# A change to a kernel

A Trainium2 kernel in raw Bass. Each change is traced through the code before it is run; then its result is given, and at the end why.

## The inputs

From the reference program:

~~~python
D_MODEL = 1024
BATCH = 1
SEQ = 128
DEPTH = 2
DEC_BATCH = 1
DEC_SEQ = 128
PAST_LEN = 128
GRID_W = 64
CONV_CH = 512
CONV_TAPS = 3
NA_HEADS = 8
HEAD_DIM = 64
NA_WIDTH = NA_HEADS * HEAD_DIM
WIN_ROWS = 8
WIN_COLS = 16
COL_BAND = 2 * WIN_COLS
MIX_WIDTH = CONV_CH + NA_WIDTH
SPLITS = (CONV_CH, 2 * CONV_CH, 3 * CONV_CH, 3 * CONV_CH + NA_WIDTH, 3 * CONV_CH + 2 * NA_WIDTH)
IN_WIDTH = 3 * CONV_CH + 3 * NA_WIDTH
FOURIER_GROUPS = 4
FFN_DENSE = 2816
N_EXPERTS = 8
TOP_K = 2
FFN_EXPERT = 3584
N_EVEN = (DEPTH + 1) // 2
N_ODD = DEPTH // 2
RMS_EPS = 1e-6
NEG_INF = -1e30
kernel_name = 'hybrid_diffusion_prefix_trunk_step'
_drawn_inputs = setup_inputs
def setup_inputs(seed: int = 0) -> dict:
    key = jax.random.key(seed)
    ks = jax.random.split(key, 24)
    nrm = jax.random.normal
    f32 = jnp.float32
    D = D_MODEL
    return {
        'x_prompt': nrm(ks[0], (BATCH, SEQ, D), f32),
        'x_sample': nrm(ks[1], (DEC_BATCH, DEC_SEQ, D), f32),
        'c': nrm(ks[2], (DEC_BATCH, D), f32),
        'cache_k': nrm(ks[3], (DEC_BATCH, N_EVEN, NA_HEADS, PAST_LEN, HEAD_DIM), f32),
        'cache_v': nrm(ks[4], (DEC_BATCH, N_EVEN, NA_HEADS, PAST_LEN, HEAD_DIM), f32),
        'c_ctx': nrm(ks[5], (D,), f32),
        'ada_w': nrm(ks[6], (DEPTH, D, 6 * D), f32) * (0.5 * D ** -0.5),
        'ada_b': nrm(ks[7], (DEPTH, 6 * D), f32) * 0.02,
        'norm1_g': 1.0 + 0.02 * nrm(ks[8], (DEPTH, D), f32),
        'norm2_g': 1.0 + 0.02 * nrm(ks[9], (DEPTH, D), f32),
        'w_in': nrm(ks[10], (N_EVEN, D, IN_WIDTH), f32) * D ** -0.5,
        'conv_w': nrm(ks[11], (N_EVEN, CONV_TAPS, CONV_CH), f32) * CONV_TAPS ** -0.5,
        'rpb': nrm(ks[12], (N_EVEN, NA_HEADS, 2 * WIN_ROWS - 1, 2 * WIN_COLS - 1), f32) * 0.1,
        'w_out': nrm(ks[13], (N_EVEN, MIX_WIDTH, D), f32) * MIX_WIDTH ** -0.5,
        'ffn_w1': nrm(ks[14], (N_EVEN, D, FFN_DENSE), f32) * D ** -0.5,
        'ffn_w3': nrm(ks[15], (N_EVEN, D, FFN_DENSE), f32) * D ** -0.5,
        'ffn_w2': nrm(ks[16], (N_EVEN, FFN_DENSE, D), f32) * FFN_DENSE ** -0.5,
        'fourier_w': nrm(ks[17], (N_ODD, D, D), f32) * D ** -0.5,
        'router_w': nrm(ks[18], (N_ODD, D, N_EXPERTS), f32) * D ** -0.5,
        'router_b': nrm(ks[19], (N_ODD, N_EXPERTS), f32) * 0.01,
        'moe_w1': nrm(ks[20], (N_ODD, N_EXPERTS, D, FFN_EXPERT), f32) * D ** -0.5,
        'moe_w3': nrm(ks[21], (N_ODD, N_EXPERTS, D, FFN_EXPERT), f32) * D ** -0.5,
        'moe_w2': nrm(ks[22], (N_ODD, N_EXPERTS, FFN_EXPERT, D), f32) * FFN_EXPERT ** -0.5,
        'final_g': 1.0 + 0.02 * nrm(ks[23], (D,), f32),
    }
def setup_inputs(seed=0):
    import zlib
    import numpy as np
    out = dict(_drawn_inputs(seed))
    spreads = {}
    factors = {'norm1_g': 3.006,
     'norm2_g': 3.89,
     'rpb': 8.0,
     'router_b': 34.416,
     'final_g': 8.403,
     'cache_k': 8.0,
     'cache_v': 8.0}
    for name, (base, spread) in spreads.items():
        noise = np.random.default_rng([zlib.crc32(name.encode()), seed]).standard_normal(out[name].shape)
        drawn = base * np.exp(spread * noise) if base else spread * noise
        out[name] = __import__('jax').numpy.asarray(drawn.astype(out[name].dtype))
    for name, factor in factors.items():
        out[name] = (out[name] * factor).astype(out[name].dtype)
    return out
~~~

## The kernel

This version passes the check below. Parts that the changes do not touch are left out, as marked.

~~~python
from contextlib import ExitStack
import concourse.bass as bass
from concourse import mybir
F32 = mybir.dt.float32
F32R = mybir.dt.float32r
I32 = mybir.dt.int32
U32 = mybir.dt.uint32
ALU = mybir.AluOpType
ACT = mybir.ActivationFunctionType
AX_X = mybir.AxisListType.X
P = 128
D = 1024
KT = D // P
NG = 2
T = NG * P
# ... lines 16 to 26 left out
EXPERTS = 8
# ... lines 28 to 33 left out
COLS = 512
HALF = 2048
RAW = 7
STAGE = 3
AHEAD = STAGE - 1
ROT = 4
FFN_SLICES = -(-FFN // COLS)
# ... lines 41 to 47 stand in the diff
def placed(table):
    at, out = 0, {}
    for name, n in table:
        out[name] = (at, at + n)
        at += n
    return out, at
# ... lines 54 to 56 left out
def dense_plan():
    plan, whole = [], set()
    def by_rows(name, u):
        for half in range(2):
            plan.append((name, slice(half * D // 2, (half + 1) * D // 2), slice(u * COLS, (u + 1) * COLS)))
    def by_cols(name, c, n=COLS // 2):
        plan.append((name, slice(0, D), slice(c, c + n)))
    def ada(l, units, direct=False):
        for u in units:
            by_rows(f"ada{l}", u)
            if direct:
                whole.update((len(plan) - 2, len(plan) - 1))
# ... lines 69 to 110 left out
PLAN, WHOLE = dense_plan()
MOE_PLAN = moe_plan()
N_PRE = len(PLAN)
SPLIT = [n for n in range(N_PRE) if n not in WHOLE]
N_SPLIT = len(SPLIT)
# ... lines 116 to 119 left out
def _build(ctx, nc, ins, outs, consts, dft_consts):
    def sb(name, shape, dt=F32):
        return ctx.enter_context(nc.sbuf_tensor(name, shape, dt))
    def sem(name):
        return ctx.enter_context(nc.semaphore(name))
    raw = sb("raw", [P, RAW, HALF])
    w_hi = sb("w_hi", [P, STAGE, HALF], F32R)
    w_lo = sb("w_lo", [P, STAGE, HALF], F32R)
    xT = sb("xT", [P, KT, T])
# ... lines 129 to 136 left out
    mods = sb("mods", [P, 2, 48, NG])
# ... lines 138 to 150 left out
    def region(*shape, of=arena):
        n = 1
        for s in shape:
            n *= s
        a = of[:, free[0]:free[0] + n]
        free[0] += n
        assert free[0] <= of.shape[1]
        names = "abcd"[:len(shape)]
        if len(shape) > 1:
            a = a.rearrange(f"p ({' '.join(names)}) -> p {' '.join(names)}", **dict(zip(names, shape)))
        return a
    qT, kT = region(4, T), region(4, T)
    v_tok = region(NG, COLS)
    k_tok = region(COLS)
    conv_u, conv_c = region(4, T), region(4, T)
    kc_tok, vc_tok = region(COLS), region(COLS)
    kcT = region(PAIRS, P)
    bias = region(HEADS, P)
    probs, probsT = region(2, 3 * P), region(2, 3 * P)
    free[0] = 2 * 4 * T + NG * COLS + COLS
    ffn_silu, ffn_prod = region(2, T), region(2, T)
    ffn_end = free[0]
    free[0] = 0
    dftn = region(2, KT, T)
# ... lines 175 to 181 stand in the diff
    moe_silu, moe_g = region(2, COLS), region(2, COLS)
    y_slot = region(D)
    free[0] = 0
    h_r = [region(KT, T, of=rnd) for _ in range(2)]
    mix_r = [region(KT, T, of=rnd) for _ in range(2)]
    free[0] = 2 * KT * T
    ffn_r = [region(2, 4, T, of=rnd) for _ in range(2)]
    f_r = h_r
    free[0] = 0
    hg_r = [region(KT, SLOTS, of=rnd) for _ in range(2)]
    gt_r = [region(2, 4, SLOTS, of=rnd) for _ in range(2)]
    def C(name):
        a, b = CONST_AT[name]
        return cst[:, a:b]
# ... lines 196 to 198 left out
    ident, ones, mask, earlier = C("ident"), C("ones"), C("mask"), C("earlier")
    diag = C("diag")[0:BIAS_COLS]
# ... lines 201 to 204 left out
    ROWS = 4
# ... lines 206 to 212 left out
    gap, gap_exp, gate_den = small[:, 64:66], small[:, 66:68], small[:, 68:70]
# ... lines 214 to 216 left out
    chosen = small[:, 112:128].rearrange("p (g e) -> p g e", g=NG)
    gates = small[:, 128:144].rearrange("p (g e) -> p g e", g=NG)
    rank = small[:, 144:160].rearrange("p (g e) -> p g e", g=NG)
    counts = small[:, 160:168]
    most_f = small[:, 168:169]
    ps = ctx.enter_context(nc.psum_tensor("ps", [P, 8, 512], F32))
    raw_full = [sem(f"raw_full{i}") for i in range(RAW)]
    hi_done, lo_done = sem("hi_done"), sem("lo_done")
    part_used = sem("part_used")
    whole_used = sem("whole_used")
    in_vec, in_const, in_x, in_cache, in_small, in_dft = (
        sem(n) for n in ("in_vec", "in_const", "in_x", "in_cache", "in_small", "in_dft"))
    mm_done = sem("mm_done")
    evac_done = sem("evac_done")
    dve_step = sem("dve_step")
    cond_silu, cond_hi, cond_ready = sem("cond_silu"), sem("cond_hi"), sem("cond_ready")
    sq_done = sem("sq_done")
    std_ready = sem("std_ready")
    h_scaled = sem("h_scaled")
    h_ready = sem("h_ready")
    h_round = sem("h_round")
    h_rest = sem("h_rest")
    sc_full, sc_free, mx_ready, exp_done = sem("sc_full"), sem("sc_free"), sem("mx_ready"), sem("exp_done")
    p_ready, pt_full, pt_copied, pv_done = sem("p_ready"), sem("pt_full"), sem("pt_copied"), sem("pv_done")
    up_done, silu_done, g_done, down_done = sem("up_done"), sem("silu_done"), sem("g_done"), sem("down_done")
    tok_full, tok_copied = sem("tok_full"), sem("tok_copied")
# ... lines 243 to 249 stand in the diff
    give_built = sem("give_built")
    give_full, give_copied = sem("give_full"), sem("give_copied")
    hg_full, hg_hi, hg_lo = sem("hg_full"), sem("hg_hi"), sem("hg_lo")
    e_used = sem("e_used")
    e_silu, e_g = sem("e_silu"), sem("e_g")
    e_turned, gt_hi, gt_lo = sem("e_turned"), sem("gt_hi"), sem("gt_lo")
    y_out = sem("y_out")
    e_spread = sem("e_spread")
    acc_added = sem("acc_added")
    moe_added = sem("moe_added")
    y_ready = sem("y_ready")
    out_kv, out_y = sem("out_kv"), sem("out_y")
    CREDIT = STAGE
    def half_view(buf, slot, h):
        name, rows, cols = h
        r, n = (rows.stop - rows.start) // P, cols.stop - cols.start
        return buf[:, slot, 0:r * n].rearrange("p (k n) -> p k n", n=n)
    def moe_half(name, s, half):
        if name == "w2":
            return name, slice(s * COLS + half * 256, s * COLS + half * 256 + 256), slice(0, D)
        return name, slice(half * D // 2, (half + 1) * D // 2), slice(s * COLS, (s + 1) * COLS)
# ... lines 271 to 287 left out
    def _(pe):
# ... lines 289 to 305 left out
        def weights(name):
# ... lines 307 to 311 left out
            pe.wait_ge(lo_done, i + 1)
            raw_free[n] = (lo_done, i + 1)
            return half_view(w_hi, i % STAGE, PLAN[n]), half_view(w_lo, i % STAGE, PLAN[n])
        def whole_weights(name, freed):
# ... lines 316 to 318 left out
            pe.wait_ge(raw_full[n % RAW], 16 * (n // RAW + 1))
# ... lines 320 to 325 left out
        def mm(out, lhsT, rhs, first, last, **kw):
            return pe.matmul(out, lhsT, rhs, start=first, stop=last, **kw)
# ... lines 328 to 351 left out
        def ada_whole(l, u):
            b = bank()
            for part in range(2):
                if part == 0:
                    wholes[0] += 1
                w = whole_weights(f"ada{l}", (mm_done, signals[0] + 1) if part else (whole_used, wholes[0]))
                for k in range(4):
                    last = mm(b[0:NG], cond[:, 4 * part + k, :], w[:, k, :], part == 0 and k == 0, part == 1 and k == 3)
                if part == 0:
                    last.then_inc(whole_used, 1)
            done(last)
            rows_at[l, u] = len(rows_at) % ROWS, turn[0], NG
        def ada_turn(l, *units):
            for u in units:
                slot, written, n = rows_at[l, u]
# ... lines 367 to 372 left out
        def project(name, src, chunk_hook=None, chunk_ready=None, half_hook=None):
            for part in range(2):
                w = weights(name)
                for j in range(2):
                    b = bank()
                    for k in range(KT):
                        if chunk_ready and part == 0 and j == 0:
                            chunk_ready(k)
                        sl = slice(j * P, (j + 1) * P)
# ... lines 382 to 398 left out
        def h_tokens(ready, before=0):
            tokens_n[0] += 1
            for half in range(2):
                pe.wait_ge(ready, before + 4 * (half + 1))
                for g in range(NG):
                    for i in range(4):
                        last = pe.transpose(ps[:, 4 + 2 * half + g, i * P:(i + 1) * P],
                                            hT[:, 4 * half + i, g * P:(g + 1) * P], ident)
                    last.then_inc(tok_full, 1)
# ... lines 408 to 411 left out
        def bias_table(q):
            b = bank()
            pe.wait_ge(evac_done, rpb_turn)
            for i in range(16):
                kc = 16 * q + i
                last = mm(b[0:GRID_W, 24 * i:24 * (i + 1)], diag[:, GRID_W - 1 - kc:2 * GRID_W - 1 - kc], rpbT[:],
# ... lines 418 to 420 left out
        for g in range(NG):
            for half in range(2):
                transposes([tok[:, g, (4 * half + i) * P:(4 * half + i + 1) * P] for i in range(4)])
        at_turn["x"] = turn[0]
# ... lines 425 to 436 stand in the diff
        ada_turn(0, 1)
        ada_products(0, 3)
        ada_turn(0, 2, 3)
        bias_table(0)
# ... lines 441 to 450 left out
        for part in range(2):
            w = weights("win")
            for g in range(NG):
                for k in range(4):
                    kt = 4 * part + k
                    sl = slice(g * P, (g + 1) * P)
                    last = mm3(banks[g], (h_r[0][:, kt, sl], h_r[1][:, kt, sl]), (w[0][:, k, :], w[1][:, k, :]),
# ... lines 458 to 465 left out
        def scores(h):
# ... lines 467 to 472 left out
            mm(b[:, 2 * P:3 * P], qT[o:o + HD, c, P:T], kcT[o:o + HD, c, :], True, True).then_inc(sc_full, 1)
# ... lines 474 to 524 left out
        def up(s):
            for pair, c in enumerate(range(0, ffn_cols(s), COLS // 2)):
                banks_ = [4 + (ups[0] + i) % 4 for i in range(2)]
                for n, name in enumerate(("w1", "w3")):
                    w = weights(name)
                    for i in range(2):
                        if n == 0 and ups[0] + i >= 4:
                            pe.wait_ge(g_done, ups[0] + i - 3)
                        for k in range(KT):
                            if s == 0 and c == 0 and n == 0 and i == 0:
                                pe.wait_ge(h_rest, KT + k + 1)
                            sl = slice(i * P, (i + 1) * P)
# ... lines 537 to 550 left out
        def down(s):
            for part in range(ffn_cols(s) * 2 // COLS):
                w = weights("w2")
                for i in range(2):
                    f = 2 * part + i
                    pe.wait_ge(g_done, 4 * s + f + 1)
                    for o in range(KT):
                        sl = slice(o * P, (o + 1) * P)
# ... lines 559 to 616 left out
        ada_whole(1, 10)
        ada_products(1, 11)
        ada_turn(1, 10, 11)
        halves_at["router"] = half_n[0]
        at_turn["router"] = turn[0]
        pe.wait_ge(h_ready, 4 * KT)
        b = bank()
        for g in range(NG):
# ... lines 625 to 630 stand in the diff
        b = bank()
# ... lines 632 to 653 stand in the diff
                at[0] += 1
                slot = (N_SPLIT + i) % STAGE
                pe.wait_ge(lo_done, N_SPLIT + i + 1 + MOE_HALVES * job)
                h = moe_half(*MOE_PLAN[i])
                return half_view(w_hi, slot, h), half_view(w_lo, slot, h)
            def up(s, n):
                b = ps[:, 2 + 2 * (s % 2) + n, :]
                for part in range(2):
# ... lines 662 to 666 left out
                    last.then_inc(e_used, 1)
            def turn_g(s):
                pe.wait_ge(e_g, MOE_SLICES * job + s + 1)
                b = ps[:, 6 + s % 2, :]
                for i in range(4):
                    last = pe.transpose(b[:, i * SLOTS:(i + 1) * SLOTS], moe_g[:, s % 2, i * P:(i + 1) * P], ident)
                last.then_inc(e_turned, 1)
            def down(s, part):
                w = half()
                pe.wait_ge(gt_lo, MOE_SLICES * job + s + 1)
                for i in range(2):
                    f = 2 * part + i
                    for o in range(2):
                        sl = slice(o * COLS, (o + 1) * COLS)
                        last = mm3(ps[:, o, :], (gt_r[0][:, s % 2, f, :], gt_r[1][:, s % 2, f, :]),
# ... lines 682 to 688 stand in the diff
                elif s == 1:
                    pe.wait_ge(acc_added, 4 * job + CREDIT)
                else:
                    pe.wait_ge(e_g, MOE_SLICES * job + s - 1)
                up(s, 0)
                if s:
                    turn_g(s - 1)
                up(s, 1)
# ... lines 697 to 710 stand in the diff
            down(MOE_SLICES - 1, 1)
            pe.wait_ge(give_copied, job + 1)
            for q in range(4):
                if q % 2 == 0:
                    pe.wait_ge(y_out, 2 * job + q // 2 + 1)
                for i in range(2):
# ... lines 717 to 732 stand in the diff
    def _(sp):
        dense = {"ada0": ins["ada_w"][0], "ada1": ins["ada_w"][1], "win": ins["w_in"][0], "wout": ins["w_out"][0],
                 "wf": ins["fourier_w"][0], "w1": ins["ffn_w1"][0], "w3": ins["ffn_w3"][0], "w2": ins["ffn_w2"][0]}
        vec_loads = [(0, 1, KT, ins["c_ctx"].rearrange("(k p) -> k p", p=P)),
                     (8, 1, KT, ins["c"][0].rearrange("(k p) -> k p", p=P)),
# ... lines 738 to 742 left out
        for at, tile, n, src in vec_loads:
            sp.dma_start(vec_rows[at:at + n, tile, :], src).then_inc(in_vec, 16)
# ... lines 745 to 747 left out
        for n, (name, rows, cols) in enumerate(PLAN):
            if n >= RAW:
                sp.wait_ge(*raw_free[n - RAW])
            sp.dma_start(half_view(raw, n % RAW, PLAN[n]),
                         dense[name][rows, cols].rearrange("(k p) n -> p k n", p=P)).then_inc(raw_full[n % RAW], 16)
        def load_expert(job, e):
            for i, h in enumerate(MOE_PLAN):
                name, rows, cols = moe_half(*h)
                slot = (N_PRE + i) % RAW
                if i < RAW:
                    sp.wait_ge(*raw_free[N_PRE + i - RAW])
                sp.wait_ge(lo_done, N_SPLIT + i - RAW + 1 + MOE_HALVES * job)
                src = ins["moe_" + name][0, bass.ds(e, 1), rows, cols].rearrange("o (k p) n -> p (o k) n", p=P)
                sp.dma_start(half_view(raw, slot, (name, rows, cols)), src).then_inc(raw_full[slot], 16)
# ... lines 762 to 768 left out
        for half in range(2):
            for g in range(NG):
                sp.wait_ge(tok_copied, 8 + 2 * half + g + 1)
                sl = slice(half * COLS, (half + 1) * COLS)
                sp.dma_start(outs[g][0][:, sl], tok[:, g, sl]).then_inc(out_y, 16)
        sp.wait_ge(out_y, 64)
    @block.gpsimd
    def _(pool):
# ... lines 777 to 788 left out
        pool.dma_start(router_bias[:], ins["router_b"][0:1, :].to_broadcast([P, EXPERTS])).then_inc(in_small, 16)
        round_h(0)
        pool.wait_ge(evac_done, at_turn["cache"])
        for n, src in ((2, k_tok), (3, v_tok[:, 0, :])):
            pool.dma_start(outs[n][0, 0].rearrange("h s d -> s h d"),
                           src.rearrange("s (h d) -> s h d", h=HEADS)).then_inc(out_kv, 16)
        pool.wait_ge(out_kv, 32)
        pool.wait_ge(evac_done, at_turn["wout"])
        pool.dma_start(dft, dft_consts).then_inc(in_dft, 16)
        pool.wait_ge(in_dft, 16)
# ... lines 799 to 805 stand in the diff
        def split_ahead(used):
            while split[0] < min(used + AHEAD, N_SPLIT):
                i = split[0]
                split[0] += 1
                n = SPLIT[i]
                act.wait_ge(raw_full[n % RAW], 16 * (n // RAW + 1))
                if i >= STAGE:
                    act.wait_ge(*used_up[i - STAGE])
                act.activation(half_view(w_hi, i % STAGE, PLAN[n]), half_view(raw, n % RAW, PLAN[n]),
                               ACT.Copy).then_inc(hi_done, 1)
# ... lines 816 to 820 left out
        act.activation(cond_r[:, 0:4 * KT].rearrange("p (k v) -> p k v", v=4)[:, :, 0:2], cond[:],
                       ACT.Copy).then_inc(cond_silu, 1)
        def norm(k, ready, first, used, meanwhile=None):
            for c in range(KT):
                act.wait_ge(ready, first(c))
                act.activation(hT[:, c, :], xT[:, c, :], ACT.Square).then_inc(sq_done, 1)
            split_ahead(used)
# ... lines 828 to 831 left out
            if k < 4:
                l, half = k // 2, k % 2
                for c in range(KT):
                    act.wait_ge(h_scaled, KT * k + c + 1)
                    for g in range(NG):
                        sl = slice(g * P, (g + 1) * P)
# ... lines 838 to 841 left out
        def h_tokens():
            for q in range(4):
                act.wait_ge(tok_full, tokens_n[0] + 1)
                tokens_n[0] += 1
                act.activation(tok[:, q % 2, (q // 2) * COLS:(q // 2 + 1) * COLS], ps[:, 4 + q, :],
                               ACT.Copy).then_inc(tok_copied, 1)
        norm(0, evac_done, lambda c: at_turn["x"], 0)
        for i in range(12):
# ... lines 850 to 856 left out
            if 2 <= i < HEADS + 2:
# ... lines 858 to 861 left out
                act.activation(probsT[:, h % 2, :], ps[:, 6 + h % 2, 0:3 * P], ACT.Copy).then_inc(pt_copied, 1)
        split_ahead(halves_at["wout"])
        def wout_chunk(c):
            split_ahead(turn_half_of(at_turn["wout"] + c))
            return at_turn["wout"] + c + 1
        def wf_chunk(c):
            t = at_turn["wf"] + c if c < 4 else at_turn["wf_1"] + c - 4
            split_ahead(turn_half_of(t))
            return t + 1
        def ffn_chunk(c):
            split_ahead(halves_at["ffn_end"])
# ... lines 873 to 875 left out
        for a in range(FFN // P):
            split_ahead(up_half[a])
            act.wait_ge(up_done, a + 1)
            if a >= 2:
                act.wait_ge(g_done, a - 1)
            act.activation(ffn_silu[:, a % 2, :], ps[:, 4 + a % 4, 0:T], ACT.Silu).then_inc(silu_done, 1)
        norm(2, ffn_added, ffn_chunk, norm_half(2))
# ... lines 883 to 905 stand in the diff
            def gt_round(s):
                act.wait_ge(e_turned, MOE_SLICES * job + s + 1)
                act.activation(gt_r[0][:, s % 2, :, :], ps[:, 6 + s % 2, :].rearrange("p (f s) -> p f s", f=4),
                               ACT.Copy).then_inc(gt_hi, 1)
            split_to(4)
            silu(0)
            split_to(6)
            for s in range(1, MOE_SLICES):
                base = MOE_PLAN.index(("w1", s, 0))
                split_to(base + 4)
# ... lines 916 to 923 stand in the diff
            act.wait_ge(give_full, job + 1)
            act.activation(giveT, ps[:, 7, 0:T], ACT.Copy).then_inc(give_copied, 1)
# ... lines 926 to 941 stand in the diff
    def _(dve):
        turn = [0]
        signals = [0]
        steps = [0]
        split = [0]
        def split_ahead(used):
            while split[0] < min(used + AHEAD, N_SPLIT):
                i = split[0]
                split[0] += 1
                n = SPLIT[i]
                dve.wait_ge(hi_done, i + 1)
                dve.tensor_tensor(half_view(w_lo, i % STAGE, PLAN[n]), half_view(raw, n % RAW, PLAN[n]),
                                  half_view(w_hi, i % STAGE, PLAN[n]).bitcast(F32), ALU.subtract).then_inc(lo_done, 1)
        def full(heads=None):
            n = turn[0]
            turn[0] += 1
            if heads is None:
                if turn_half[signals[0]]:
                    split_ahead(turn_half[signals[0]])
# ... lines 961 to 965 left out
        def link(ins_):
            steps[0] += 1
            ins_.then_inc(dve_step, 1)
            dve.wait_ge(dve_step, steps[0])
# ... lines 970 to 972 left out
        def split_turn(dst, b):
            link(dve.tensor_copy(dst[0], b))
            dve.tensor_tensor(dst[1], b, dst[0].bitcast(F32), ALU.subtract).then_inc(evac_done, 1)
# ... lines 976 to 978 left out
        def ada_rows_out(whole=False):
            slot = rows_n[0] % ROWS
            rows_n[0] += 1
            n = NG if whole else 4
            dve.tensor_copy(ada_rows[0:n, slot, :], full()[0:n, :]).then_inc(evac_done, 1)
        def ada_mods(l, *units):
            for u in units:
# ... lines 986 to 988 left out
                dve.tensor_tensor(mods[:, l, 4 * u:4 * u + 4, :], b[:, 0:8].rearrange("p (c v) -> p c v", c=4),
                                  bias_, ALU.add).then_inc(evac_done, 1)
# ... lines 991 to 997 left out
        def mean_square():
            b = full()
            dve.tensor_scalar(var[:], b[:, 0:T], 1.0 / D, EPS, ALU.mult, ALU.add).then_inc(evac_done, 1)
        def scale_rows(k):
# ... lines 1002 to 1004 left out
            for c in range(KT + lag):
                if c < KT and k < 4:
                    dve.tensor_tensor(hT[:, c, :], xT[:, c, :], rstd[:], ALU.mult).then_inc(h_scaled, 1)
                elif c < KT:
                    dve.scalar_tensor_tensor(hT[:, c, :], xT[:, c, :], vecB[:, 16 + c:17 + c], rstd[:], ALU.mult,
                                             ALU.mult).then_inc(y_ready, 1)
                if k < 2 and c >= lag:
                    d = c - lag
                    dve.wait_ge(h_round, KT * k + d + 1)
                    dve.tensor_tensor(h_r[1][:, d, :], hT[:, d, :], h_r[0][:, d, :].bitcast(F32),
                                      ALU.subtract).then_inc(h_rest, 1)
        def residual(l, part, chunks):
            for c in chunks:
                b = full()
                for g in range(NG):
                    sl = slice(g * P, (g + 1) * P)
                    last = dve.scalar_tensor_tensor(xT[:, c, sl], b[:, sl], mods[:, l, 8 * part + c, g:g + 1],
                                                    xT[:, c, sl], ALU.mult, ALU.add)
# ... lines 1023 to 1026 left out
        def bias_table(q):
            b = full()[:, 0:384].rearrange("p (k h r) -> p h k r", h=HEADS, r=BIAS_ROWS)
            for qr in range(GRID_R):
                rows = slice(qr * GRID_W, (qr + 1) * GRID_W)
                for kr in range(GRID_R):
                    cols = slice(kr * GRID_W + 16 * q, kr * GRID_W + 16 * q + 16)
                    m = mask[0:GRID_W, cols].rearrange("p (o k) -> p o k", o=1).to_broadcast([GRID_W, HEADS, 16])
                    last = dve.tensor_tensor(bias[rows, :, cols], b[0:GRID_W, :, :, kr - qr + 1], m, ALU.add)
            last.then_inc(evac_done, 1)
        for g in range(NG):
            for half in range(2):
                copy_turn(xT[:, 4 * half:4 * half + 4, g * P:(g + 1) * P],
                          lambda b: b.rearrange("p (c t) -> p c t", c=4))
        dve.wait_ge(cond_silu, 2)
        cond_v = cond_r[:, 0:4 * KT].rearrange("p (k v) -> p k v", v=4)
# ... lines 1042 to 1051 stand in the diff
        ada_rows_out()
        ada_mods(0, 2, 3)
        coefs(0)
        scale_rows(0)
        bias_table(0)
# ... lines 1057 to 1066 left out
        def soften(h):
# ... lines 1068 to 1070 left out
            b = ps[:, 4 + h % 2, 0:3 * P].rearrange("p (n t) -> p n t", n=3)
            s = probs[:, h % 2, :].rearrange("p (n t) -> p n t", n=3)
            dve.tensor_scalar(s[:, 0:3:2, :], b[:, 0:3:2, :], SCALE, None, ALU.mult)
            dve.scalar_tensor_tensor(s[:, 1, :], b[:, 1, :], SCALE, bias[:, h, :], ALU.mult, ALU.add).then_inc(sc_free, 1)
# ... lines 1075 to 1077 left out
            dve.tensor_scalar(neg_max[:, h % 2, :], row_max[:, h % 2, :], -1.0, None, ALU.mult).then_inc(mx_ready, 1)
        def normalise(h):
# ... lines 1080 to 1082 left out
            dve.tensor_scalar(probs[:, h % 2, P:3 * P], probs[:, h % 2, P:3 * P], row_inv[:, h % 2, 1:2], None,
                              ALU.mult).then_inc(p_ready, 1)
# ... lines 1085 to 1092 left out
        for i in range(12):
# ... lines 1094 to 1097 left out
            elif part == 1:
                dve.tensor_tensor(conv_u[:, c, :], b[:, 0:T], conv_c[:, c, :], ALU.mult).then_inc(evac_done, 1)
            else:
                dve.tensor_tensor(conv_u[:, c, :], b[:, 0:T], conv_c[:, c, :], ALU.mult).then_inc(evac_done, 1)
# ... lines 1102 to 1126 left out
        ada_rows_out(whole=True)
        ada_last = (0, 10)
        for a in range(FFN // P):
# ... lines 1130 to 1134 left out
            dve.tensor_tensor(ffn_r[1][:, s % 2, f, :], ffn_prod[:, a % 2, :], ffn_r[0][:, s % 2, f, :].bitcast(F32),
                              ALU.subtract).then_inc(g_done, 1)
# ... lines 1137 to 1146 left out
        for c in range(KT):
            for g in range(NG):
                sl = slice(g * P, (g + 1) * P)
# ... lines 1150 to 1154 left out
        ada_rows_out(whole=True)
# ... lines 1156 to 1158 left out
        ada_rows_out(whole=True)
# ... lines 1160 to 1179 left out
        split_ahead(norm_half(3))
        scale_rows(3)
        ada_rows_out(whole=True)
        ada_rows_out()
        ada_mods(1, 10, 11)
        b = full()
        dve.tensor_tensor(logits, b[:, 0:16].rearrange("p (g e) -> p g e", g=NG),
                          router_bias[:].rearrange("p (o e) -> p o e", o=1).to_broadcast([P, NG, EXPERTS]),
                          ALU.add).then_inc(evac_done, 1)
# ... lines 1189 to 1191 left out
        link(last)
        for g in range(NG):
            last = dve.max_index(idx[:, g, :], top[:, g, :], logits[:, g, :])
        link(last)
        dve.tensor_tensor(gap.rearrange("p (g o) -> p g o", o=1), top[:, :, 1:2], top[:, :, 0:1],
                          ALU.subtract).then_inc(gap_ready, 1)
        link(dve.tensor_copy(idx_f, idx[:]))
        for g in range(NG):
            dve.tensor_scalar(hot_1[:, g, :], C("expert_ids"), idx_f[:, g, 0:1], None, ALU.is_equal)
# ... lines 1201 to 1236 stand in the diff
                dve.tensor_tensor(moe_g[:, s % 2, :], ps[:, 3 + 2 * (s % 2), :], moe_silu[:, s % 2, :],
                                  ALU.mult).then_inc(e_g, 1)
            def gt_remainder(s):
# ... lines 1240 to 1245 stand in the diff
                base = MOE_PLAN.index(("w1", s, 0))
                split_to(base + 4)
# ... lines 1248 to 1255 stand in the diff
            last.then_inc(give_built, 1)
# ... lines 1257 to 1267 stand in the diff
        link(dve.reciprocal(gate_1, gate_den))
        link(dve.tensor_tensor(gate_2, gate_1, gap_exp, ALU.mult))
        for g in range(NG):
            last = dve.tensor_scalar(gates[:, g, :], hot_1[:, g, :], gate_1[:, g:g + 1], None, ALU.mult)
        link(last)
        for g in range(NG):
# ... lines 1274 to 1298 stand in the diff
    import numpy as np
    table, dft = np.zeros((P, CONST_N), np.float32), np.zeros((P, DFT_N), np.float32)
    def put(name, a):
        out, (lo, hi) = (table, CONST_AT[name]) if name in CONST_AT else (dft, DFT_AT[name])
        out[:a.shape[0], lo:hi] = a.reshape(a.shape[0], hi - lo)
# ... lines 1304 to 1306 left out
    put("ones", np.ones((P, P)))
# ... lines 1308 to 1311 left out
    put("slot_ids", np.tile(np.arange(SLOTS), (P, 1)))
    put("expert_ids", np.tile(np.arange(EXPERTS), (P, 1)))
# ... lines 1314 to 1329 left out
def kernel(**inputs):
# ... lines 1331 to 1336 left out
    for name in _INS:
        a = _np.ascontiguousarray(inputs[name])
        arrays[f"in_{name}"] = a
        ins[name] = nc.dram_tensor(f"in_{name}", a.shape, _mybir.dt.from_np(a.dtype), kind="ExternalInput").ap()
# ... lines 1341 to 1350 left out
~~~

## The check

Each version is built for the chip and then run in the instruction-level simulator with its race detector on. The run must end, and the outputs must be finite and agree with the reference within bounds. A version can fail by a data race, a semaphore race, a deadlock, NaN or inf, wrong values, a read of memory that it has not written, or a refusal by the build. The simulator fills memory that was never written with NaN and refuses most reads of bytes that still belong to an earlier tile.

## Change 1, to the kernel above

~~~diff
--- before.py
+++ after.py
@@ -41,7 +41,6 @@
 MOE_SLICES = FFE // COLS
 MOE_HALVES = 6 * MOE_SLICES
 SLOTS = 128
-ROUNDS = T // SLOTS
 CONSTS = [("ident", P), ("ones", P), ("mask", P), ("earlier", P), ("slot_ids", SLOTS), ("expert_ids", EXPERTS),
           ("diag", 2 * GRID_W - 1), ("pair_sum", NG)]
 DFT_CONSTS = [("dft_pos", 2 * P), ("dft_cos", 2 * FGC), ("dft_sin", 2 * FGC)]
@@ -175,7 +174,7 @@
     free[0] = max(free[0], ffn_end)
     dft = region(DFT_N)
     free[0] = 0
-    take = region(NG, EXPERTS + 1, SLOTS)
+    take = region(NG, SLOTS)
     give = region(NG, SLOTS)
     giveT = region(T)
     acc = region(KT, T)
@@ -243,7 +242,7 @@
     ffn_added = sem("ffn_added")
     chosen_ready = sem("chosen_ready")
     gap_ready, gap_exp_done = sem("gap_ready"), sem("gap_exp_done")
-    acc_zero = sem("acc_zero")
+    acc_zero, acc_again = sem("acc_zero"), sem("acc_again")
     most_ready = sem("most_ready")
     rank_moved = sem("rank_moved")
     take_built = sem("take_built")
@@ -425,12 +424,12 @@
         pe.wait_ge(cond_silu, 1)
         ada_whole(0, 0)
         norm_sum(0)
+        ada_whole(0, 1)
         pe.wait_ge(in_cache, 32)
         transposes([kc_tok[:, i * P:(i + 1) * P] for i in range(4)])
         pe.wait_ge(in_small, 16 * (HEADS + 2))
         transposes([rpb_rows[:]])
         rpb_turn = turn[0]
-        ada_whole(0, 1)
         ada_turn(0, 0)
         pe.wait_ge(cond_ready, 1)
         ada_products(0, 2)
@@ -625,6 +624,8 @@
             for k in range(KT):
                 last = mm(b[:, EXPERTS * g:EXPERTS * (g + 1)], hT[:, k, g * P:(g + 1) * P], router[:, k, :],
                           k == 0, k == KT - 1)
+                if g == 0 and k == 0:
+                    last.then_inc(e_used, CREDIT)
         done(last)
         h_tokens(h_ready, 3 * KT)
         pe.wait_ge(chosen_ready, 1)
@@ -632,22 +633,23 @@
         mm(b[:, 0:8], earlier, chosen[:, 0, :], True, True)
         mm(b[:, 8:16], earlier, chosen[:, 1, :], True, False)
         mm(b[:, 8:16], ones, chosen[:, 0, :], False, True)
-        mm(b[:, 16:24], ones, chosen[:, 0, :], True, False).then_inc(e_used, CREDIT)
+        mm(b[:, 16:24], ones, chosen[:, 0, :], True, False)
         done(mm(b[:, 16:24], ones, chosen[:, 1, :], False, True))
         pe.wait_ge(evac_done, turn[0])
         pe.wait_ge(tok_copied, 4 * tokens_n[0])
-        def gather(e, banks_ready):
+        def gather(job, banks_ready=None):
+            pe.wait_ge(take_built, job + 1)
             for q in range(2):
                 b = ps[:, 6 + q, :]
-                if q == 1:
+                if q == 1 and banks_ready:
                     banks_ready()
                 for i in range(4):
                     c = 4 * q + i
                     for g in range(NG):
                         last = mm(b[:, i * SLOTS:(i + 1) * SLOTS], tok[:, g, c * P:(c + 1) * P],
-                                  take[:, g, bass.ds(e, 1), :].rearrange("p o s -> p (o s)"), g == 0, g == NG - 1)
+                                  take[:, g, :], g == 0, g == NG - 1)
                 last.then_inc(hg_full, 1)
-        def expert(job, e, r):
+        def expert(job, last_one=False):
             at = [0]
             def half():
                 i = at[0]
@@ -682,7 +684,7 @@
                                    (w[0][:, i, sl], w[1][:, i, sl]), s == 0 and f == 0,
                                    s == MOE_SLICES - 1 and f == 3)
                 last.then_inc(e_used, 1)
-            pe.wait_ge(hg_lo, 2 * (job + r + 1))
+            pe.wait_ge(hg_lo, 2 * (job + 1))
             for s in range(MOE_SLICES):
                 if s == 0:
                     pe.wait_ge(acc_added, 4 * job - 2 + CREDIT)
@@ -697,14 +699,17 @@
                 if 0 < s < MOE_SLICES - 1:
                     down(s - 1, 0)
                     down(s - 1, 1)
-            gather(e + 1, lambda: pe.wait_ge(gt_lo, MOE_SLICES * job + MOE_SLICES - 1))
+            if not last_one:
+                gather(job + 1, lambda: pe.wait_ge(gt_lo, MOE_SLICES * job + MOE_SLICES - 1))
             down(MOE_SLICES - 2, 0)
-            pe.wait_ge(hg_lo, 2 * (job + r + 1) + 1)
+            if not last_one:
+                pe.wait_ge(hg_lo, 2 * (job + 1) + 1)
             turn_g(MOE_SLICES - 1)
             down(MOE_SLICES - 2, 1)
             down(MOE_SLICES - 1, 0)
             pe.wait_ge(give_built, job + 1)
-            pe.wait_ge(hg_lo, 2 * (job + r + 1) + 2)
+            if not last_one:
+                pe.wait_ge(hg_lo, 2 * (job + 1) + 2)
             for g in range(NG):
                 last = pe.transpose(ps[0:SLOTS, 7, g * P:(g + 1) * P], give[:, g, :], ident)
             last.then_inc(give_full, 1)
@@ -717,16 +722,17 @@
                     c = 2 * q + i
                     last = mm(ps[:, 2 + q, i * T:(i + 1) * T], y_slot[:, c * P:(c + 1) * P], giveT, True, True)
                 last.then_inc(e_spread, 1)
-        pe.wait_ge(take_built, 1)
-        gather(0, lambda: None)
-        with pe.Fori(0, EXPERTS) as e:
-            expert(e, e, 0)
+        gather(0)
+        with pe.Fori(0, EXPERTS - 1) as e:
+            expert(e)
+        expert(EXPERTS - 1, last_one=True)
         most_here = pe.value_load(most[0:1, 0:1], min_val=0, max_val=T)
         with pe.If(most_here > SLOTS):
-            pe.wait_ge(take_built, 2)
-            gather(0, lambda: None)
-            with pe.Fori(0, EXPERTS) as e:
-                expert(e + EXPERTS, e, 1)
+            pe.wait_ge(moe_added, KT)
+            gather(EXPERTS)
+            with pe.Fori(EXPERTS, 2 * EXPERTS - 1) as job:
+                expert(job)
+            expert(2 * EXPERTS - 1, last_one=True)
         norm_sum(4)
         h_tokens(y_ready)
     @block.sync
@@ -799,7 +805,6 @@
         round_h(1)
         pool.wait_ge(evac_done, at_turn["router"])
         pool.memset(acc, 0.0).then_inc(acc_zero, 1)
-        pool.memset(take[:, :, EXPERTS, :], 0.0).then_inc(acc_zero, 1)
     @block.scalar
     def _(act):
         split = [0]
@@ -883,23 +888,21 @@
         h_tokens()
         norm(3, evac_done, wf_chunk, norm_half(3))
         split_ahead(N_SPLIT)
-        act.wait_ge(gap_ready, 1)
-        act.activation(gap_exp, gap, ACT.Exp).then_inc(gap_exp_done, 1)
-        h_tokens()
-        def hg_round(job, r, q):
-            act.wait_ge(hg_full, 2 * (job + r) + q + 1)
+        def hg_round(job, q):
+            act.wait_ge(hg_full, 2 * job + q + 1)
             act.activation(hg_r[0][:, 4 * q:4 * q + 4, :], ps[:, 6 + q, :].rearrange("p (c s) -> p c s", c=4),
                            ACT.Copy).then_inc(hg_hi, 1)
-        def expert(job, r):
-            at = [0]
+        def split_half(job, i):
+            slot, m = (N_SPLIT + i) % STAGE, N_PRE + i
+            act.wait_ge(raw_full[m % RAW], 16 * (m // RAW + 1) + 16 * (MOE_HALVES // RAW) * job)
+            act.wait_ge(e_used, MOE_HALVES * job + i - STAGE + 1 + CREDIT)
+            act.activation(w_hi[:, slot, :], raw[:, m % RAW, :], ACT.Copy).then_inc(hi_done, 1)
+        def expert(job, last_one=False):
+            at = [STAGE]
             def split_to(n):
                 while at[0] < n:
-                    i = at[0]
+                    split_half(job, at[0])
                     at[0] += 1
-                    slot, m = (N_SPLIT + i) % STAGE, N_PRE + i
-                    act.wait_ge(raw_full[m % RAW], 16 * (m // RAW + 1) + 16 * (MOE_HALVES // RAW) * job)
-                    act.wait_ge(e_used, MOE_HALVES * job + i - STAGE + 1 + CREDIT)
-                    act.activation(w_hi[:, slot, :], raw[:, m % RAW, :], ACT.Copy).then_inc(hi_done, 1)
             def silu(s):
                 act.wait_ge(e_used, MOE_HALVES * job + MOE_PLAN.index(("w1", s, 1)) + 1 + CREDIT)
                 act.activation(moe_silu[:, s % 2, :], ps[:, 2 + 2 * (s % 2), :], ACT.Silu).then_inc(e_silu, 1)
@@ -916,8 +919,9 @@
                 silu(s)
                 gt_round(s - 1)
                 split_to(base + 6)
-            hg_round(job + 1, r, 0)
-            hg_round(job + 1, r, 1)
+            if not last_one:
+                hg_round(job + 1, 0)
+                hg_round(job + 1, 1)
             split_to(MOE_HALVES - 1)
             gt_round(MOE_SLICES - 1)
             split_to(MOE_HALVES)
@@ -926,16 +930,30 @@
             act.wait_ge(e_used, MOE_HALVES * job + MOE_HALVES + CREDIT)
             for o in range(2):
                 act.activation(y_slot[:, o * COLS:(o + 1) * COLS], ps[:, o, :], ACT.Copy).then_inc(y_out, 1)
+            if not last_one:
+                for i in range(STAGE):
+                    split_half(job + 1, i)
+        split_half(0, 0)
+        h_tokens()
+        act.wait_ge(gap_ready, 1)
+        act.activation(gap_exp, gap, ACT.Exp).then_inc(gap_exp_done, 1)
+        for i in range(1, STAGE):
+            split_half(0, i)
         for q in range(2):
-            hg_round(0, 0, q)
-        with act.Fori(0, EXPERTS) as e:
-            expert(e, 0)
+            hg_round(0, q)
+        with act.Fori(0, EXPERTS - 1) as e:
+            expert(e)
+        expert(EXPERTS - 1, last_one=True)
         most_here = act.value_load(most[0:1, 0:1], min_val=0, max_val=T)
         with act.If(most_here > SLOTS):
+            for i in range(STAGE):
+                split_half(EXPERTS, i)
             for q in range(2):
-                hg_round(EXPERTS, 1, q)
-            with act.Fori(0, EXPERTS) as e:
-                expert(e + EXPERTS, 1)
+                hg_round(EXPERTS, q)
+            with act.Fori(EXPERTS, 2 * EXPERTS - 1) as job:
+                expert(job)
+            expert(2 * EXPERTS - 1, last_one=True)
+            act.wait_ge(moe_added, 2 * KT)
         norm(4, moe_added, lambda c: c + 1, N_SPLIT)
         h_tokens()
     @block.vector
@@ -1042,10 +1060,10 @@
         dve.tensor_tensor(cond_v[:, :, 2:4], cond[:], cond_v[:, :, 0:2].bitcast(F32), ALU.subtract).then_inc(cond_ready, 1)
         ada_rows_out(whole=True)
         mean_square()
+        split_ahead(0)
+        ada_rows_out(whole=True)
         copy_turn(kcT, lambda b: b.rearrange("p (c t) -> p c t", c=4))
         copy_turn(rpbT[:], lambda b: b[0:BIAS_COLS, 0:24])
-        split_ahead(0)
-        ada_rows_out(whole=True)
         ada_mods(0, 0)
         ada_rows_out()
         ada_mods(0, 1)
@@ -1201,36 +1219,44 @@
             last = dve.tensor_scalar(hot_2[:, g, :], C("expert_ids"), idx_f[:, g, 1:2], None, ALU.is_equal)
         link(last)
         dve.tensor_tensor(chosen, hot_1, hot_2, ALU.add).then_inc(chosen_ready, 1)
+        dve.wait_ge(hi_done, N_SPLIT + 1)
+        dve.tensor_tensor(w_lo[:, N_SPLIT % STAGE, :], raw[:, N_PRE % RAW, :], w_hi[:, N_SPLIT % STAGE, :].bitcast(F32),
+                          ALU.subtract).then_inc(lo_done, 1)
         b = full()
         dve.tensor_copy(counts, b[:, 16:24]).then_inc(acc_added, CREDIT)
         dve.tensor_copy(rank, b[:, 0:16].rearrange("p (g e) -> p g e", g=NG)).then_inc(evac_done, 1)
         dve.wait_ge(evac_done, turn[0])
         link(dve.reduce_max(most_f, counts, AX_X))
         dve.tensor_copy(most[:], most_f).then_inc(most_ready, 1)
-        def build_take(r):
-            if r:
-                dve.tensor_scalar(rank, rank, -float(SLOTS), None, ALU.add).then_inc(rank_moved, 1)
-                dve.wait_ge(rank_moved, r)
-            for e in range(EXPERTS):
-                for g in range(NG):
-                    last = dve.tensor_scalar(take[:, g, e, :], C("slot_ids"), rank[:, g, e:e + 1],
-                                             chosen[:, g, e:e + 1], ALU.is_equal, ALU.mult)
+        def build_take(e):
+            for g in range(NG):
+                last = dve.tensor_scalar(take[:, g, :], C("slot_ids"), rank[:, g, bass.ds(e, 1)],
+                                         chosen[:, g, bass.ds(e, 1)], ALU.is_equal, ALU.mult)
             last.then_inc(take_built, 1)
-        def hg_remainder(job, r, q):
-            dve.wait_ge(hg_hi, 2 * (job + r) + q + 1)
+        def hg_remainder(job, q):
+            dve.wait_ge(hg_hi, 2 * job + q + 1)
             dst = hg_r[1][:, 4 * q:4 * q + 4, :]
             dve.tensor_tensor(dst, ps[:, 6 + q, :].rearrange("p (c s) -> p c s", c=4),
                               hg_r[0][:, 4 * q:4 * q + 4, :].bitcast(F32), ALU.subtract).then_inc(hg_lo, 1)
-        def expert(job, e, r):
-            at = [0]
+        def split_half(job, i):
+            m, slot = N_PRE + i, (N_SPLIT + i) % STAGE
+            dve.wait_ge(hi_done, N_SPLIT + i + 1 + MOE_HALVES * job)
+            dve.tensor_tensor(w_lo[:, slot, :], raw[:, m % RAW, :], w_hi[:, slot, :].bitcast(F32),
+                              ALU.subtract).then_inc(lo_done, 1)
+        def moe_add(c, src, signal):
+            for g in range(NG):
+                sl = slice(g * P, (g + 1) * P)
+                last = dve.scalar_tensor_tensor(xT[:, c, sl], src[:, sl], mods[:, 1, 40 + c, g:g + 1], xT[:, c, sl],
+                                                ALU.mult, ALU.add)
+                if g == 0 and signal:
+                    last.then_inc(signal, 1)
+            return last
+        def expert(job, e, last_one=False):
+            at = [STAGE]
             def split_to(n):
                 while at[0] < n:
-                    i = at[0]
+                    split_half(job, at[0])
                     at[0] += 1
-                    m, slot = N_PRE + i, (N_SPLIT + i) % STAGE
-                    dve.wait_ge(hi_done, N_SPLIT + i + 1 + MOE_HALVES * job)
-                    dve.tensor_tensor(w_lo[:, slot, :], raw[:, m % RAW, :], w_hi[:, slot, :].bitcast(F32),
-                                      ALU.subtract).then_inc(lo_done, 1)
             def gate(s):
                 dve.wait_ge(e_silu, MOE_SLICES * job + s + 1)
                 dve.wait_ge(e_used, MOE_HALVES * job + MOE_PLAN.index(("w3", s, 1)) + 1 + CREDIT)
@@ -1240,6 +1266,8 @@
                 dve.wait_ge(gt_hi, MOE_SLICES * job + s + 1)
                 dve.tensor_tensor(gt_r[1][:, s % 2, :, :], ps[:, 6 + s % 2, :].rearrange("p (f s) -> p f s", f=4),
                                   gt_r[0][:, s % 2, :, :].bitcast(F32), ALU.subtract).then_inc(gt_lo, 1)
+            if not last_one:
+                build_take(e + 1)
             split_to(6)
             gate(0)
             for s in range(1, MOE_SLICES):
@@ -1248,8 +1276,9 @@
                 gt_remainder(s - 1)
                 split_to(base + 6)
                 gate(s)
-            hg_remainder(job + 1, r, 0)
-            hg_remainder(job + 1, r, 1)
+            if not last_one:
+                hg_remainder(job + 1, 0)
+                hg_remainder(job + 1, 1)
             for g in range(NG):
                 last = dve.tensor_scalar(give[:, g, :], C("slot_ids"), rank[:, g, bass.ds(e, 1)],
                                          gates[:, g, bass.ds(e, 1)], ALU.is_equal, ALU.mult)
@@ -1257,11 +1286,26 @@
             split_to(MOE_HALVES - 1)
             gt_remainder(MOE_SLICES - 1)
             split_to(MOE_HALVES)
-            for q in range(4):
-                a = acc[:, 2 * q:2 * q + 2, :]
-                dve.wait_ge(e_spread, 4 * job + q + 1)
-                dve.tensor_tensor(a, ps[:, 2 + q, :].rearrange("p (c t) -> p c t", c=2), a, ALU.add).then_inc(acc_added, 1)
-        dve.wait_ge(acc_zero, 2)
+            if not last_one:
+                for i in range(STAGE - 1):
+                    split_half(job + 1, i)
+                for q in range(4):
+                    a = acc[:, 2 * q:2 * q + 2, :]
+                    dve.wait_ge(e_spread, 4 * job + q + 1)
+                    dve.tensor_tensor(a, ps[:, 2 + q, :].rearrange("p (c t) -> p c t", c=2), a,
+                                      ALU.add).then_inc(acc_added, 1)
+                split_half(job + 1, STAGE - 1)
+            else:
+                dve.wait_ge(acc_added, 4 * job + CREDIT)
+                for c in range(KT):
+                    last = moe_add(c, acc[:, c, :], None)
+                link(last)
+                for q in range(4):
+                    dve.wait_ge(e_spread, 4 * job + q + 1)
+                    for i in range(2):
+                        moe_add(2 * q + i, ps[:, 2 + q, i * T:(i + 1) * T],
+                                None if i else acc_added).then_inc(moe_added, 1)
+        dve.wait_ge(acc_zero, 1)
         build_take(0)
         dve.wait_ge(gap_exp_done, 1)
         link(dve.tensor_scalar(gate_den, gap_exp, 1.0, None, ALU.add))
@@ -1274,25 +1318,27 @@
             last = dve.scalar_tensor_tensor(gates[:, g, :], hot_2[:, g, :], gate_2[:, g:g + 1], gates[:, g, :],
                                             ALU.mult, ALU.add)
         link(last)
+        for i in range(1, STAGE):
+            split_half(0, i)
         for q in range(2):
-            hg_remainder(0, 0, q)
-        with dve.Fori(0, EXPERTS) as e:
-            expert(e, e, 0)
+            hg_remainder(0, q)
+        with dve.Fori(0, EXPERTS - 1) as e:
+            expert(e, e)
+        expert(EXPERTS - 1, EXPERTS - 1, last_one=True)
         most_here = dve.value_load(most[0:1, 0:1], min_val=0, max_val=T)
         with dve.If(most_here > SLOTS):
-            build_take(1)
+            dve.tensor_scalar(rank, rank, -float(SLOTS), None, ALU.add).then_inc(rank_moved, 1)
+            dve.memset(acc, 0.0).then_inc(acc_again, 1)
+            dve.wait_ge(rank_moved, 1)
+            build_take(0)
+            for i in range(STAGE):
+                split_half(EXPERTS, i)
             for q in range(2):
-                hg_remainder(EXPERTS, 1, q)
-            with dve.Fori(0, EXPERTS) as e:
-                expert(e + EXPERTS, e, 1)
-            dve.wait_ge(acc_added, 4 * EXPERTS * ROUNDS + CREDIT)
-        dve.wait_ge(acc_added, 4 * EXPERTS + CREDIT)
-        for c in range(KT):
-            for g in range(NG):
-                sl = slice(g * P, (g + 1) * P)
-                last = dve.scalar_tensor_tensor(xT[:, c, sl], acc[:, c, sl], mods[:, 1, 40 + c, g:g + 1], xT[:, c, sl],
-                                                ALU.mult, ALU.add)
-            last.then_inc(moe_added, 1)
+                hg_remainder(EXPERTS, q)
+            dve.wait_ge(acc_again, 1)
+            with dve.Fori(0, EXPERTS - 1) as e:
+                expert(e + EXPERTS, e)
+            expert(2 * EXPERTS - 1, EXPERTS - 1, last_one=True)
         mean_square()
         scale_rows(4)
 def shape_constants():
~~~

### Trace

1. Hunks in order.
- `ROUNDS` is dropped.
- `take` shrinks to `[P, NG, SLOTS]`, so `give`, `giveT`, `acc`, `moe_silu`, `moe_g` and `y_slot` move down the arena.
- `acc_again` is a new semaphore.
- `ada_whole(0, 1)` moves before the cache and rpb transposes on PE; the matching evacuation moves on DVE.
- The `e_used` CREDIT moves from a count matmul to the first router matmul.
- `gather` takes a job, waits `take_built`, and reads the single `take`.
- `expert` gets `last_one`, and the loops run 7 trips plus a peeled expert.
- Pool loses the `take` memset.
- ACT and DVE split the first three halves of job+1 early (w_hi, w_lo, raw).
- DVE builds `take` per expert, and the last expert adds `acc` and PSUM banks 2 to 5 straight into `xT` through `moe_add`.
- The second round zeroes `acc` on DVE.

2. Arena. `take` is 256 words, `give` 256, `giveT` 256, `acc` 2048 (768 to 2816), `moe_silu` to 3840, `moe_g` to 4864, `y_slot` to 5888. The total shrank by 2048. Old tenants include `dftn` (0 to 4096) and `dft`, which PE read before the router turn. Pool waits `pool.wait_ge(evac_done, at_turn["router"])` before zeroing `acc`, and DVE waits `acc_zero, 1`, which the one remaining memset meets. `take` has no expert row 8 any more, so its lost memset leaves no reader behind.

3. Early move. PE order is now whole(0,0), norm sum, whole(0,1), kc, rpb. DVE order is rows_out, mean_square, `split_ahead(0)`, rows_out, kcT, rpbT. These match. `split_ahead(0)` needs two hi halves, SPLIT[0] and SPLIT[1]. If the units 0 and 1 are the only early whole ones, those are loads 4 and 5, below RAW. ACT makes them after its squares, without needing the moved turn. `rpb_turn` is still taken right after its transpose.

4. CREDIT on `e_used`. ACT waits 1, 2 and 3 for i = 0, 1, 2 (`i - STAGE + 1 + CREDIT`). All are met by the +3 on router matmul g = 0, k = 0. Do older readers of w_hi and w_lo remain? The router matmul comes after every dense matmul in PE order, and the tensor engine page of the Trainium skill states that matmuls start and complete in program order. The router does not read the weight slots. i = 3 waits 4, the first `up` increment.

5. Could the early half deadlock? ACT's `split_half(0, 0)` needs PE's router matmul, which needs `h_ready` 4*KT from ACT's earlier norm(3). DVE waits `hi_done` N_SPLIT+1 only after issuing `chosen_ready`. PE's `tok_copied` wait before gather(0) needs ACT's copies, which follow half 0. ACT then waits `gap_ready`, issued earlier by DVE. DVE reaches `gap_exp_done` after `build_take(0)`, with nothing held back from ACT. The chain ends.

6. `take` single-buffered. Trip e = 0: build 0 gives `take_built` 1, gather(0) waits 1, and `hg_full` becomes 2. ACT rounds wait `hg_full` 1 and 2, and DVE remainders wait `hg_hi` 1 and 2. Then `build_take(1)` overwrites `take`. Is gather(0) finished? DVE has seen `hg_hi` 2, which ACT gives after `hg_full` 2, so yes. e = 3: DVE has seen `hg_hi` 8, builds take 4, `take_built` 5; gather(4) waits 5. e = 6: `take_built` 8, gather(7) waits 8. Expert 7 builds none. Second round: build gives 9, and gather(8) waits 9 with `hg_full` 17 and 18 as ACT waits.

7. Banks 6 and 7 in the peeled expert, where the `hg_lo` waits are skipped. `turn_g(6)` writes bank 6, last read by remainder 4. `down(5, 0)` before it waits `gt_lo` 7*job+6, covering it. The give transposes write bank 7, last read by remainder 5, covered by the same wait. gather(8) has no `banks_ready`: bank 7 was freed by `give_copied`, bank 6 by `down(6, 0)`.

8. Early splits of job+1. ACT i = 0 waits `e_used` 42(job+1)+1; it already waited 42(job+1)+3 for `y_out`. DVE splits i = 0, 1 before `e_spread`; ACT issues these after `y_out` without needing DVE. The loads need only `lo_done` values up to 42(job+1)+N_SPLIT-4, already reached. 42 is divisible by 3 and by 7, so slots repeat. For job 8 `e_used` stands at 339 and the waits are 337 to 339. The SP loop lines are left out.

9. `acc_added`. 3, then 28 from jobs 0 to 6 gives 31; expert 7 waits 4*7+3 = 31. It adds four, 35. Job 8 waits 33 and then 35. Jobs 8 to 14 reach 63; job 15 waits 63. Each increment in expert 7 sits on the g = 0, i = 0 add, before the bank is fully read. For the second round PE waits `moe_added` KT, which closes banks 2 to 5.

10. `xT` and `acc` on DVE. The read-after-write of `xT` between the two `moe_add` passes is closed by `link(last)`. `acc` zeroing follows those reads, and `acc_again` is waited before the loop. `rank` is rewritten, then `rank_moved` is waited. ACT waits `moe_added` 2*KT inside the If, so its norm cannot read early chunks.

11. Without the If, ACT squares chunk c at `moe_added` c+1 while DVE still reads banks 2 to 5 for later chunks. Can `norm_sum(4)` write one of these? Its bank comes from `bank()`, and neither that function, `norm_sum`'s waits nor the whole turn count is printed. Banks 0 and 1 would be free through `y_out`; bank 2 or 3 would collide if the sum starts per chunk. Previously `moe_added` followed all PSUM reads. `h_tokens(y_ready)` on banks 4 to 7 comes after the whole sum. This stays open.

12. `moe_add` operands: one PSUM tensor, one SBUF tensor and a [P,1] scalar, legal on Vector. `bass.ds(e + 1, 1)` stays within 0 to 7. The `moe_added` increments fall on g = 1 in chunk order 0 to 7.

13. Weighing. Printed counts all agree, and no certain fault appears. The riskiest printed access is the overwrite of the single `take`, closed by `dve.wait_ge(hg_hi, 2 * job + q + 1)`. The residual risk is a PSUM race between the last `moe_add` reads and `norm_sum(4)`, resting on unseen lines. The forecast is a pass.

Verdict before the run: it passes the check (chance of passing: 66 in 100).

### Result

The version deadlocked.

~~~text
DeadlockException: Deadlock detected!
simulate(): machine quiescent with 49 timeline(s) still parked — deadlock:
  core 0 I-10736: parked on SemWait { wait: SyncWait { sync_type: semaphore, id: 119, ant_name: Some("dve_step"), wait_mode: sem_ge_imm, wait_value: Some(109), wait_reg: None }, receive_overhead_ns: 7 }
  core 0 I-10758: parked on SemWait { wait: SyncWait { sync_type: semaphore, id: 96, ant_name: Some("barrier_Pool_Activation_PE_DVE_SP_gather"), wait_mode: sem_ge_imm, wait_value: Some(4), wait_reg: None }, receive_overhead_ns: 8 }
[cut]
~~~

## Trying a fix

The first printed wait is on `dve_step`, value 109: a wait made by the Vector helper `link`. That helper adds one to the Python counter `steps[0]` while the kernel is built, even for code under `dve.If`. Change 1 put `link(last)` into the `last_one` branch of `expert`, and this is built twice: for job 7 outside the `If`, and for job 15 inside it. When `most_here` is at most `SLOTS`, the second increment never runs, yet every later `link` counts it. A link after the `If`, likely in `scale_rows(4)`, therefore waits for one more than `dve_step` holds, and for ever. The other printed wait, on the gather barrier, likely follows. One repair keeps the `dve_step` count the same whether or not the second round runs. A semaphore of its own, waited for at 1 in job 7 and 2 in job 15, gives that and keeps the read-after-write wait on `xT`. No other printed code under an `If` advances a shared Python counter.

~~~diff
--- before.py
+++ after.py
@@ -243,5 +243,5 @@
     chosen_ready = sem("chosen_ready")
     gap_ready, gap_exp_done = sem("gap_ready"), sem("gap_exp_done")
-    acc_zero, acc_again = sem("acc_zero"), sem("acc_again")
+    acc_zero, acc_again, acc_read = sem("acc_zero"), sem("acc_again"), sem("acc_read")
     most_ready = sem("most_ready")
     rank_moved = sem("rank_moved")
@@ -1300,5 +1300,6 @@
                 for c in range(KT):
                     last = moe_add(c, acc[:, c, :], None)
-                link(last)
+                last.then_inc(acc_read, 1)
+                dve.wait_ge(acc_read, job // EXPERTS + 1)
                 for q in range(4):
                     dve.wait_ge(e_spread, 4 * job + q + 1)
~~~

`acc_read` reaches 1 in job 7 and 2 only in job 15, matching `job // EXPERTS + 1` with plain Python jobs, so a skipped round leaves `dve_step` agreeing with `steps[0]`. The new risk is one more semaphore. The bank question of step 11 remains, but the parked link likely stands after `mean_square`, which needs `norm_sum(4)` finished, and no race was shown before it. What can still fail is mostly the final tail, which the change barely touches. Chance of passing: 86 in 100.

The patched version passed the check.

The run confirms that the deadlock on the path it took came from the skipped increment; the patched version was not run on a chip. As the block was skipped, the wait for 2 in job 15 was built but not exercised. The patch cures the fault, with no more order than `link` gave, and gives up no overlap and no part of the change. Placing the stuck link in `scale_rows(4)` is a guess at left-out lines.

## Why change 1 failed

The deciding rule comes from the code: a wait value counted in Python at build time holds only if every increment it counts also runs. Before the change no printed code in the Vector engine's `If` called `link`: `build_take(1)` waited on `rank_moved` with an explicit value. A chip would hang too on inputs that skip the block (not run): the Trainium skill's hang-debugging page names unsatisfiable semaphore waits as a cause. With the block taken, the counts would agree.

The trace in hindsight. Step 10 missed the fault, though the order that it names is real. It took the `xT` hazard as "closed by `link(last)`" and looked only at the ordering that `link` gives, assuming its wait value stays right wherever it is called. It did not ask on which paths the increment runs.

Step 13's "Printed counts all agree" is therefore false, since `dve_step` was never counted on the path that skips the block. Step 11 considered the path "Without the If", but only for PSUM banks. Its open doubt about `norm_sum(4)` concerns lines that the patched version keeps, and that version passed the race detector, which settles nothing for a chip. The counts of `take_built`, `hg_full`, `e_used` and `acc_added` in steps 6, 8 and 9 hold.

To carry over. When a change puts a helper that counts semaphore steps in Python inside a runtime `If`, count that semaphore along the path that skips the block, up to the next wait after it.
